# A change to a kernel

A Trainium2 kernel in raw Bass. Each change is traced through the code before it is run; then its result is given, and at the end why.

## The inputs

From the reference program:

~~~python
D_MODEL = 1024
BATCH = 1
SEQ = 256
DEPTH = 1
D_INNER = D_MODEL
M_WIDTH = D_INNER // 2
M_HEADS = 4
M_HEAD_DIM = M_WIDTH // M_HEADS
H_WIDTH = D_INNER - M_WIDTH
H_GROUPS = 8
HYENA_ORDER = 2
N_DIR = 2
CHUNK = 128
FILTER_EMB = 33
FILTER_HIDDEN = 64
N_SIN = 3
DECAY_TARGET = 1e-2
FAST_DECAY_PCT = 0.3
SLOW_DECAY_PCT = 1.5
D_FF = 4 * D_MODEL
N_GATE = 2 * N_DIR * M_HEADS
EPS = 1e-6
OFF_MQ = 0
OFF_MK = OFF_MQ + M_WIDTH
OFF_HV = OFF_MK + M_WIDTH
OFF_HX1 = OFF_HV + H_WIDTH
OFF_HX2 = OFF_HX1 + H_WIDTH
N_CONV = OFF_HX2 + H_WIDTH
OFF_MV = N_CONV
OFF_MO = OFF_MV + M_WIDTH
OFF_GATE = OFF_MO + M_WIDTH
N_IN = OFF_GATE + N_GATE
MIX_WIDTH = D_MODEL
ATTN_WIDTH = MIX_WIDTH // 2
POOL_WIDTH = MIX_WIDTH - ATTN_WIDTH
N_HEADS = 8
HEAD_DIM = ATTN_WIDTH // N_HEADS
DILATED_BRANCHES = ((128, 1), (512, 4), (2048, 16))
MAX_SPAN = 2048
Q_BLOCK = 128
POOL_WINDOWS = (2, 4, 8, 16)
POOL_GROUP = POOL_WIDTH // len(POOL_WINDOWS)
PEER_HEADS = 8
PEER_NKEYS = 128
N_MOD = 6
def setup_inputs(seed=0):
    out = dict(first_inputs(seed))
    for name, value in second_inputs(seed + 1).items():
        if name != "x":
            out[name + "_2"] = value
    return out
def setup_inputs(seed=0):
    import zlib
    import numpy as np
    out = dict(_drawn_inputs(seed))
    spreads = {}
    factors = {'b_ada_2': 7.25, 'norm1_g_2': 7.321, 'pool_scale_2': 5.168, 'norm2_g_2': 4.818}
    for name, (base, spread) in spreads.items():
        noise = np.random.default_rng([zlib.crc32(name.encode()), seed]).standard_normal(out[name].shape)
        drawn = base * np.exp(spread * noise) if base else spread * noise
        out[name] = __import__('jax').numpy.asarray(drawn.astype(out[name].dtype))
    for name, factor in factors.items():
        out[name] = (out[name] * factor).astype(out[name].dtype)
    return out
~~~

## The kernel

This version passes the check below. Parts that the changes do not touch are left out, as marked.

~~~python
import math
from contextlib import ExitStack
import numpy as np
import concourse.bass as bass
import concourse.mybir as mybir
P = 128
T = 256
TT = T // P
D = 1024
DC = D // P
FF = 4 * D
HALF = 512
HC = HALF // P
M_HEADS = 4
FILTER_EMB, FILTER_HIDDEN = 33, 64
A_HEADS, A_DIM = 8, 64
HEAD_ORDER = (0, 2, 4, 6, 1, 3, 5, 7)
BRANCHES = ((128, 1), (512, 4), (2048, 16))
WINDOWS = (2, 4, 8, 16)
PAD = 16
PEER_HEADS, NKEYS, TOPK = 8, 128, 16
SLOTS = PEER_HEADS * TOPK
GROUPS = 8
N_MOD = 6
EPS = 1e-6
NEG = -1e30
LOWEST = -3.0e38
BESIDE = 36
GROUP = 4
RING = 4
# ... lines 31 to 36 left out
AX = mybir.AxisListType
# ... lines 38 to 70 left out
class Queue:
    def __init__(self, engine, sem):
        self.engine, self.sem, self.n, self.i, self.per = engine, sem, 32, None, 0
        engine.sem_inc(sem, self.n)
    def after(self, *steps):
        for sem, value in steps:
            self.engine.wait_ge(sem, value)
    def mark(self, instruction):
        instruction.then_inc(self.sem, 1)
        self.n += 1
        return (self.sem, self.n if self.i is None else self.n + self.i * self.per)
    def enter(self, i, per):
        self.i, self.per, self.first = i, per, self.n
# ... lines 84 to 90 left out
    def before(self, nth):
        assert self.first + nth > self.per
        return (self.sem, self.i * self.per + (self.first + nth - self.per))
    def last(self):
        return (self.sem, self.n)
    def here(self, nth):
        return (self.sem, self.i * self.per + (self.first + nth))
    def last_at(self, back=0):
        return (self.sem, self.i * self.per + (self.n + back))
def build(nc, x_d, tiles_d, u_d, v_d, ada_d, cols_d, const_d, const1_d, att_d, gate_w_d, f1_d, f23_d, f4_d,
          fbias_d, poolw_d, keys_d, out_d):
    ctx = ExitStack()
    with ctx:
        def sem(name):
            return ctx.enter_context(nc.semaphore(name))
        def sb(name, shape, stack=ctx, dt=F32):
            return stack.enter_context(nc.sbuf_tensor(name, [P, *shape], dt))
        PE = Queue(nc.tensor, sem("pe_steps"))
        VE = Queue(nc.vector, sem("vector_steps"))
        SE = Queue(nc.scalar, sem("scalar_steps"))
        GP = Queue(nc.gpsimd, sem("gpsimd_steps"))
        banks = [ctx.enter_context(nc.psum_tensor(f"bank{n}", [P, 512], F32)) for n in range(8)]
        freed = {}
        def free(*numbers):
            PE.after(*(freed[b] for b in numbers if b in freed))
# ... lines 116 to 134 left out
        ident, ones = cst("ident", P), cst("ones", P)
        iota = cst("iota", P)
# ... lines 137 to 142 left out
        def load_table(function):
            n = tables[0]
            tables[0] += 1
            SE.mark(nc.scalar.activation(table_out[:, n:n + 1], eps_col, function))
# ... lines 147 to 158 left out
        def split(k, j, beside=None):
# ... lines 160 to 164 left out
            for half in range(2):
                at = slice(half * HALF, (half + 1) * HALF)
                nc.scalar.wait_ge(*used(j - 2, half))
                nc.scalar.copy(w_hi[:, k % 2, at], ring[:, k, at]).then_inc(half_rounded, 1)
# ... lines 169 to 171 left out
                nc.vector.tensor_tensor(w_lo[:, k % 2, at], ring[:, k, at], w_hi[:, k % 2, at],
                                        ALU.subtract).then_inc(half_split, 1)
# ... lines 174 to 197 left out
        def into_parts(src, at, ready):
            SE.after(*ready)
            s = SE.mark(nc.scalar.copy(h_hi[:, at:at + 2, :], src))
            VE.after(s)
            return VE.mark(nc.vector.tensor_tensor(h_lo[:, at:at + 2, :], src, h_hi[:, at:at + 2, :],
                                                   ALU.subtract))
        def linear(name, n, evict, queues, beside=None, last=False, inputs=None):
            trips = n // RING
            base = STREAM[name]
            free(*range(RING))
            def trip(i, follow=True):
                for k in range(RING):
                    j = base + i * RING + k
                    fetch(k, j, tiles_d[bass.ds(j, 1)])
                    if beside is not None and k:
                        beside(i, k - 1)
                if beside is not None:
                    beside(i, RING - 1)
                for k in range(RING):
                    j = base + i * RING + k
                    q, nth = evict.frees[k]
                    PE.after(q.before(nth))
                    if follow or k < RING - 1:
                        split((k + 1) % RING, j + 1)
                    product3(banks[k][:, 0:T], k, j, h_parts, inputs=inputs)
                    evict(k, i * RING + k, banks[k][:, 0:T], used(j))
            with nc.Fori(0, trips - last) as i:
                for q, per in queues:
                    q.enter(i, per)
                trip(i)
            if last:
                for q, per in queues:
                    q.again(trips - 1)
                trip(trips - 1, False)
            steps = [q.leave(trips) for q, _ in queues]
            for k in range(RING):
                freed[k] = evict.frees[k][0].last()
            return steps
# ... lines 236 to 248 left out
        def values(name, v_sb, scale=None):
            base = STREAM[name]
            for k in range(RING):
                fetch(k, base + k, tiles_d[base + k:base + k + 1])
            free(0, 1)
            for k in range(RING):
                split((k + 1) % RING, base + k + 1)
                for c in (2 * k, 2 * k + 1):
                    PE.after(parts_of(base + k, c % 2))
                    at = slice((c % 2) * HALF, (c % 2 + 1) * HALF)
                    for t in range(TT):
                        tokens = slice(t * P, (t + 1) * P)
                        mm = add_parts(banks[t][:, :], (h_hi[:, c, tokens], h_lo[:, c, tokens]),
                                       (w_hi[:, k % 2, at], w_lo[:, k % 2, at]), c == 0, c == DC - 1)
                    mm.then_inc(half_used, 1)
                if k < RING - 1:
                    yield None
            SE.after(used(base + RING - 1))
            for t in range(TT):
                factor = 1.0 if scale is None else scale[:, t:t + 1]
                freed[t] = SE.mark(nc.scalar.activation(v_sb[:, t, :], banks[t][:, :], ACT.Copy, scale=factor))
            yield freed[t]
        def inverse_root(summed, bank, width=D):
            SE.after(summed)
            root = freed[bank] = SE.mark(nc.scalar.activation(rstd[:, :], banks[bank][:, 0:T], ACT.Sqrt,
                                                              bias=eps_col, scale=1.0 / width))
# ... lines 275 to 288 left out
        def chunk_square(src, c, bank, ready, square=square):
# ... lines 290 to 300 left out
        def part_chunk(src, c, gain, ready, shift=None):
            SE.after(ready)
            rounded = SE.mark(nc.scalar.activation(h_hi[:, c, :], src[:, c, :], ACT.Identity,
                                                   scale=1.0 if gain is None else gain,
                                                   bias=0.0 if shift is None else shift))
# ... lines 306 to 340 left out
        with ExitStack() as one:
# ... lines 342 to 344 left out
            v_sb = sb("v_sb", [TT, HALF], one)
            og = sb("og", [HC, T], one)
            mixT = sb("mixT", [DC, T], one)
# ... lines 348 to 382 left out
            h_ready = [steps[DC // 2 - 1], steps[DC - 1]]
# ... lines 384 to 386 left out
            normed = inverse_rms(4, s)
# ... lines 388 to 411 left out
            def input_gates():
# ... lines 413 to 421 left out
                return SE.mark(nc.scalar.activation(gates[0:16, :], gates[0:16, :], ACT.Identity,
                                                    bias=col("b_gates", rows=16)))
            scaled = square
            def taps(k, at, ready):
                dst, z = cv_room[:, bass.ds(at, 1), :], scaled[:, k:k + 1, :]
                SE.after(ready)
                s = SE.mark(nc.scalar.activation(dst, z, ACT.Identity, bias=col_at("conv_b", at - 1),
                                                 scale=col_at("tap1", at - 1)))
# ... lines 430 to 461 left out
            value_tiles = values("value", v_sb, rstd_col)
# ... lines 463 to 470 left out
            def row(name):
# ... lines 472 to 474 left out
            for kind in range(4):
                bank = banks[4 + kind % 2]
# ... lines 477 to 480 left out
            v_ready = next(value_tiles)
# ... lines 482 to 591 left out
            yi = cv[:, HC:DC, :].rearrange("p (a b) n -> p a (b n)", a=TT)
            prod = sb("prod", [TT, HALF], one)
            def multiply_spectra(order, done):
                VE.after(spectra[order])
                for f in range(TT):
# ... lines 597 to 604 left out
                    s2 = VE.mark(nc.vector.tensor_tensor(yr[:, f, :], yr[:, f, :], prod[:, f, :], ALU.subtract))
                    freed[2 * f] = s2
                    VE.after(s2)
                    s3 = freed[2 * f + 1] = VE.mark(nc.vector.tensor_tensor(prod[:, f, :], im, k_n, ALU.mult))
                    VE.after(s3)
                    s4 = VE.mark(nc.vector.tensor_tensor(yi[:, f, :], yi[:, f, :], prod[:, f, :], ALU.add))
# ... lines 611 to 617 left out
            hm = mixT[:, 0:HC, :]
            def mlstm_head(h):
                scores, peaks, negms, gate = banks[4], banks[5], banks[6], banks[7]
                den = peaks
                PE.after(qk_ready, rows_ready)
                free(4, 5, 6, 7)
                for t in range(TT):
                    mm = nc.tensor.matmul(scores[:, t * T:(t + 1) * T], cv[:, 16 + h, t * P:(t + 1) * P],
# ... lines 626 to 634 left out
                for t in range(TT):
                    s = freed[5] = VE.mark(nc.vector.tensor_tensor(k_tok[:, t, :], peaks[:, :], dir_mask[:, t, :],
                                                                   ALU.add))
                    SE.after(s)
                    for d in range(2):
                        at = (d * TT + t) * M_HEADS + h
                        e = SE.mark(nc.scalar.activation(k_tok[:, t, d * T:(d + 1) * T],
                                                         k_tok[:, t, d * T:(d + 1) * T], ACT.Exp,
                                                         bias=ccol[:, at:at + 1]))
                    VE.after(e)
                    s = VE.mark(nc.vector.scalar_tensor_tensor(
                        k_tok[:, t, :].rearrange("p (d n) -> p d n", d=2),
                        scores[:, t * T:(t + 1) * T].unsqueeze(1).to_broadcast([P, 2, T]), float(P) ** -0.5,
                        k_tok[:, t, :].rearrange("p (d n) -> p d n", d=2), ALU.mult, ALU.mult))
                g = freed[6] = SE.mark(nc.scalar.activation(guard[:, :], negms[:, :], ACT.Exp))
                VE.after(used(STREAM["ogate"] + h))
                freed[7] = VE.mark(nc.vector.tensor_tensor(og[:, h, :], gate[:, 0:T], rstd[:, :], ALU.mult))
# ... lines 652 to 654 left out
                summed = PE.mark(mm)
                for t in range(TT):
                    mm = nc.tensor.matmul(scores[:, :], v_sb[:, t, h * P:(h + 1) * P], k_tok[:, t, :],
                                          start=t == 0, stop=t == TT - 1)
                nums = PE.mark(mm)
                VE.after(summed, g)
# ... lines 661 to 665 left out
                freed[5] = s
                s = VE.mark(nc.vector.reciprocal(parts[:, :], parts[:, :]))
                VE.after(s, nums)
                s = freed[4] = VE.mark(nc.vector.tensor_tensor(parts[:, :], scores[:, :], parts[:, :], ALU.mult))
                VE.after(s)
                return VE.mark(nc.vector.tensor_tensor(hm[:, h, :], parts[:, 0:T], parts[:, T:2 * T], ALU.add))
            mlstm_head(0)
            PE.after(s4)
            for t in range(TT):
                at = slice(t * P, (t + 1) * P)
                free(t)
                for n, (mat, y) in enumerate(((inv_cos, yr), (inv_sin, yi))):
# ... lines 678 to 682 left out
                z_ready = freed[t] = VE.mark(nc.vector.tensor_tensor(zx[:, 0, t, :], banks[t][:, :], zx[:, 1, t, :],
# ... lines 684 to 688 left out
            SE.after(VE.last())
            VE.after(SE.mark(nc.scalar.activation(og[:, :, :], og[:, :, :], ACT.Sigmoid)), hm_ready)
            load_table(ACT.Sqrt)
            hm_ready = VE.mark(nc.vector.tensor_tensor(hm[:, :, :], hm[:, :, :], og[:, :, :], ALU.mult))
            group_root = {"head": rows["lf"][:, 0, :], "group": rows["row_a"][:, 0, :]}
            def add_group_squares(name, bank, src, c, sq, ready):
                SE.after(ready)
                PE.after(SE.mark(nc.scalar.activation(sq[:, c, :], src[:, c, :], ACT.Square)))
                sums = c1v(name + "_sums", HC * GROUPS)[:, c * GROUPS:(c + 1) * GROUPS]
                if c == 0:
                    free(bank)
                return PE.mark(nc.tensor.matmul(banks[bank][0:GROUPS, 0:T], sums, sq[:, c, :], start=c == 0,
                                                stop=c == HC - 1))
            def inverse_roots(name, bank, summed, n):
                SE.after(summed)
                root = group_root[name][0:GROUPS, :]
                freed[bank] = SE.mark(nc.scalar.activation(root, banks[bank][0:GROUPS, 0:T], ACT.Sqrt,
                                                           bias=eps_col[0:GROUPS, :], scale=1.0 / n))
                VE.after(freed[bank])
                return VE.mark(nc.vector.reciprocal(root, root))
            def group_normalise(name, src, dst_at, room, gain_name, ready):
                PE.after(ready)
                free(room, room + 1)
                steps = []
                for c in range(HC):
                    mm = nc.tensor.matmul(banks[room + c // 2][:, (c % 2) * T:(c % 2 + 1) * T],
                                          c1v("group_rows", HC * P, GROUPS)[:, c * P:(c + 1) * P],
# ... lines 716 to 718 left out
                for b in range(2):
                    VE.after(steps[b])
                    for c in (2 * b, 2 * b + 1):
                        s = VE.mark(nc.vector.scalar_tensor_tensor(
                            mixT[:, dst_at + c, :], src[:, c, :], col(gain_name, c),
                            banks[room + b][:, (c % 2) * T:(c % 2 + 1) * T], ALU.mult, ALU.mult))
                    freed[room + b] = s
                    at = dst_at + 2 * b
                    done = into_parts(mixT[:, at:at + 2, :], at, [s])
                return done
            for c in range(HC):
                summed = add_group_squares("head", 6, hm, c, square, hm_ready)
            heads_root = inverse_roots("head", 6, summed, HALF // M_HEADS)
# ... lines 732 to 734 left out
            for c in range(HC + 1):
                if c < HC:
                    dst = banks[c][:, 0:T]
                    free(c)
                    for n, (mat, y) in enumerate(((inv_cos, yr), (inv_sin, yi))):
# ... lines 740 to 743 left out
                    freed[c] = VE.mark(nc.vector.tensor_tensor(zT[:, c, :], dst, cv[:, 8 + c, :], ALU.mult))
                    z_ready.append(freed[c])
                if c:
                    summed = add_group_squares("group", 7, zT, c - 1, scratch, z_ready[c - 1])
            heads_done = group_normalise("head", hm, 0, 4, "mlstm_norm", heads_root)
            groups_root = inverse_roots("group", 7, summed, HALF // GROUPS)
            h_ready = [heads_done, group_normalise("group", zT, HC, 0, "hyena_norm", groups_root)]
            yT = cv[:, 0:DC, :]
            clear_sumsq()
            y_ready, summed = copied_layer("out", DC, yT, squares=True, inputs=h_ready)
            VE.after(y_ready)
            normed = inverse_rms(4, summed)
            VE.after(normed)
            steps, parts, lag = [], [], 2
            for c in range(DC + lag):
                if c < DC:
                    steps.append(residual_chunk(yT, c, col("norm_mix_post", c)))
                if c >= lag:
                    parts.append(part_chunk(xT, c - lag, col("norm_mlp_pre", c - lag), steps[c - lag]))
                    summed = chunk_square(xT, c - lag, 5, steps[c - lag])
            normed = inverse_root(summed, 5)
            h_ready = [parts[DC // 2 - 1], parts[DC - 1]]
            mix_done = normed
        with ExitStack() as two:
# ... lines 768 to 777 left out
            load_table(ACT.Sqrt)
            GP.after(mix_done)
            VE.after(GP.mark(nc.gpsimd.memset(acc[:, :], 0.0)))
            begun = SE.last()
            def added(half, b):
                return VE.before(b + 1 if half else 2 * b + 2)
            def ada_load(half, i, b):
# ... lines 785 to 787 left out
                nc.sync.dma_start(ada_w[b][:, :], ada_d[bass.ds(i, 1), :, q * NQ:(q + 1) * NQ]
                                  .rearrange("a p n -> p (a n)")).then_inc(ada_loaded[b], 16)
            def ada_add(half, i, b):
# ... lines 791 to 794 left out
                VE.mark(nc.vector.scalar_tensor_tensor(dst, ada_w[b][:, :], sc[:, bass.ds(i, 1)], dst,
                                                       ALU.mult, ALU.add))
            relu = sb("relu", [RING, T], two)
            class Relu2:
                frees = [(VE, 2 * k + 1) for k in range(RING)]
                def __call__(self, k, chunk, psum, done):
                    VE.after(done, GP.before(2 * k + 2))
                    s = VE.mark(nc.vector.scalar_tensor_tensor(relu[:, k, :], psum, 0.0, rstd[:, :], ALU.max,
                                                               ALU.mult))
                    GP.after(s)
                    squared = GP.mark(nc.gpsimd.tensor_tensor(square[:, k, :], relu[:, k, :], relu[:, k, :],
                                                              ALU.mult))
                    SE.after(s)
                    rounded = SE.mark(nc.scalar.activation(ff_hi[:, bass.ds(chunk, 1), :], relu[:, k:k + 1, :],
                                                           ACT.Square))
                    GP.after(squared, rounded)
                    GP.mark(nc.gpsimd.tensor_tensor(ff_lo[:, bass.ds(chunk, 1), :], square[:, k:k + 1, :],
                                                    ff_hi[:, bass.ds(chunk, 1), :], ALU.subtract))
                    ada_add(0, VE.i, k)
            VE.after(normed)
            steps = linear("mlp_in", FF // P, Relu2(), [(SE, RING), (VE, 2 * RING), (GP, 2 * RING)],
                           lambda i, k: ada_load(0, i, k), inputs=h_ready)
            PE.after(*steps)
            VE.after(VE.last())
            clear_sumsq()
            base = STREAM["mlp_out"]
            free(4)
            with nc.Fori(0, DC) as i:
                SE.enter(i, 2)
                GP.enter(i, 1)
                VE.enter(i, RING)
                for k in range(RING):
                    fetch(k, base + i * RING + k, tiles_d[bass.ds(base + i * RING + k, 1)])
                    ada_load(1, i, k)
                PE.after(SE.before(SE.per))
                for k in range(RING):
                    j = base + i * RING + k
                    split((k + 1) % RING, j + 1)
                    product3(banks[4][:, 0:T], k, j, lambda c: (ff_hi[:, k * DC + c, :], ff_lo[:, k * DC + c, :]),
                             first=k == 0, last=k == RING - 1)
                    ada_add(1, i, k)
                SE.after(used(base + i * RING + RING - 1))
                SE.mark(nc.scalar.copy(yT[:, bass.ds(i, 1), :], banks[4][:, 0:T].unsqueeze(1)))
                add_square(0, banks[4][:, 0:T])
            y_ready = freed[4] = SE.leave(DC)
            summed = GP.leave(DC)
            acc_ready = VE.leave(DC)
            normed = inverse_rms(5, summed)
            PE.after(acc_ready)
            free(6)
            for n in range(N_MOD * DC):
                mm = nc.tensor.matmul(banks[6][:, n:n + 1], acc[:, n * P:(n + 1) * P], ones[:, 0:1], start=True,
                                      stop=True)
            mm = PE.mark(mm)
            VE.after(y_ready, normed)
            steps = []
            for c in range(DC):
                steps.append(residual_chunk(yT, c, col("norm_mlp_post", c)))
                summed = chunk_square(xT, c, 4, steps[c])
            VE.after(mm)
            freed[6] = VE.mark(nc.vector.tensor_tensor(mod[:, :], banks[6][:, 0:N_MOD * DC],
                                                       col("b_ada", 0, N_MOD * DC), ALU.add))
            VE.after(freed[6])
            VE.after(adaptive_gain("norm1", 1))
            h_ready = adaptive_parts(scratch, inverse_root(summed, 4), 0)
        with ExitStack() as three:
            qk = sb("qk", [DC, T], three)
            v_sb = sb("v2_sb", [TT, HALF], three)
            up = sb("up", [HC, PAD + T], three)
            sums = [sb(f"sums{b}", [PAD + T], three) for b in range(2)]
            mixed = sb("mixed", [HC, T], three)
            mixT = sb("mixT2", [DC, T], three)
# ... lines 867 to 875 stand in the diff
            loaded_att = load(nc.gpsimd, "att", att[:, :], att_d)
            loaded_poolw = load(nc.gpsimd, "poolw", poolw[:, :, :], poolw_d)
            padded = GP.mark(nc.gpsimd.memset(up[:, :, 0:PAD], 0.0))
            for b in range(2):
                padded = GP.mark(nc.gpsimd.memset(sums[b][:, 0:PAD], 0.0))
            (qk_ready,) = copied_layer("qk", DC, qk, inputs=h_ready)
            PE.after(qk_ready)
            base = STREAM["pool_in"]
            for k in range(RING):
                free(k)
                fetch(k, base + k, tiles_d[base + k:base + k + 1])
                split((k + 1) % RING, base + k + 1)
                product3(banks[k][:, 0:T], k, base + k, h_parts)
# ... lines 889 to 896 stand in the diff
                    dst, w = sums[n % 2], 2**n
                    s = VE.mark(nc.vector.tensor_tensor(dst[:, PAD:PAD + T], src[:, PAD:PAD + T],
                                                        src[:, PAD - w:PAD + T - w], ALU.add))
                    VE.after(s)
                    src = dst[:, :]
                at = COUNT_AT + g * T
                s = VE.mark(nc.vector.tensor_tensor(mixed[:, g, :], src[:, PAD:PAD + T], att[:, at:at + T],
                                                    ALU.mult))
# ... lines 905 to 985 stand in the diff
                    VE.after(done)
                    dst = xT[:, bass.ds(chunk, 1), :]
                    s = VE.mark(nc.vector.scalar_tensor_tensor(dst, psum.unsqueeze(1),
                                                               mod[:, bass.ds(chunk + 2 * DC, 1)], dst,
                                                               ALU.mult, ALU.add))
# ... lines 991 to 997 stand in the diff
        before_peer.close()
# ... lines 999 to 1005 stand in the diff
        left = view(112, 2 * PEER_HEADS, NKEYS)
        h_whole = view(120, DC, T)
        GP.after(h_ready[1], SE.last(), PE.last())
        loaded_keys = load(nc.gpsimd, "keys", keys[:, :, :], keys_d)
        (pq_ready,) = copied_layer("peer_q", 2 * PEER_HEADS, pq, last=True, inputs=h_ready)
        PE.after(pq_ready, loaded_keys)
        with ExitStack() as four:
            cand, pairs = score, left
            top_v = sb("top_v", [2 * PEER_HEADS, TOPK], four)
            top_i = sb("top_i", [2 * PEER_HEADS, TOPK], four, U32)
            best2 = sb("best2", [TT, PEER_HEADS, TOPK], four)
            best_i = sb("best_i", [PEER_HEADS, TOPK], four, U32)
            pos_i = sb("pos_i", [PEER_HEADS, TOPK], four, U32)
            key_f = sb("key_f", [2 * PEER_HEADS, TOPK], four)
            pos_f = sb("pos_f", [2, PEER_HEADS, TOPK], four)
            peak = sb("best_peak", [PEER_HEADS], four)
            zsum = sb("zsum", [TT, PEER_HEADS], four)
            slot2 = sb("slot2", [TT, 3, SLOTS], four)
            VE.after(pq_ready)
            whole_ready = VE.mark(nc.vector.tensor_tensor(h_whole, h_hi[:, :, :], h_lo[:, :, :], ALU.add))
            free(*range(8))
# ... lines 1027 to 1034 left out
            for t, dst in ((0, score), (1, second)):
                for g in range(4):
                    s = freed[4 * t + g] = SE.mark(nc.scalar.copy(
# ... lines 1038 to 1040 left out
            def activate(first, n, in_parts):
                base = N_TILES + first
                with nc.Fori(0, n // RING) as i:
                    SE.enter(i, RING)
                    for k in range(RING):
                        fetch(k, base + i * RING + k, u_d[bass.ds(i * RING + first + k, 1)])
                    for k in range(RING):
# ... lines 1048 to 1055 left out
                        SE.mark(nc.scalar.activation(acts[:, bass.ds(i * RING + first + k, 1), :],
                                                     banks[k][:, 0:T].unsqueeze(1), ACT.Gelu))
                return SE.leave(n // RING)
            load_table(ACT.Gelu)
            activate(0, BESIDE, False)
            whole[0] += BESIDE
            def top16(n, src, rest, values, indices, ready):
                VE.after(*ready)
                for r in range(n):
                    s = VE.mark(nc.vector.max(values(r, 0), src(r)))
                VE.after(s)
                for r in range(n):
                    VE.mark(nc.vector.max_index(indices(r, 0), values(r, 0), src(r)))
                    s = VE.mark(nc.vector.match_replace(rest(r), values(r, 0), src(r), LOWEST))
                VE.after(s)
                for r in range(n):
                    s = VE.mark(nc.vector.max(values(r, 1), rest(r)))
                VE.after(s)
                for r in range(n):
                    s = VE.mark(nc.vector.max_index(indices(r, 1), values(r, 1), rest(r)))
# ... lines 1076 to 1078 left out
            for t in range(TT):
# ... lines 1080 to 1086 left out
                first = v4[:, :, 0, :].unsqueeze(3).to_broadcast([P, PEER_HEADS, TOPK, TOPK])
                other = v4[:, :, 1, :].unsqueeze(2).to_broadcast([P, PEER_HEADS, TOPK, TOPK])
                s = VE.mark(nc.vector.tensor_tensor(cand4, first, other, ALU.add))
# ... lines 1090 to 1095 left out
                s = VE.mark(nc.vector.tensor_copy(peak[:, :].unsqueeze(2), best_v[:, :, 0:1]))
                VE.after(s)
                s = VE.mark(nc.vector.tensor_tensor(best_v, best_v,
                                                    peak[:, :].unsqueeze(2).to_broadcast([P, PEER_HEADS, TOPK]),
                                                    ALU.subtract))
                for c, (op, n) in enumerate(((ALU.logical_shift_right, 4), (ALU.bitwise_and, TOPK - 1))):
# ... lines 1102 to 1109 left out
                count = iota[:, 0:TOPK].unsqueeze(1).unsqueeze(1).to_broadcast([P, PEER_HEADS, TOPK, TOPK])
                for c in range(2):
                    place = pos_f[:, c, :, :].unsqueeze(3).to_broadcast([P, PEER_HEADS, TOPK, TOPK])
                    table = k4[:, :, c, :].unsqueeze(2).to_broadcast([P, PEER_HEADS, TOPK, TOPK])
                    s = VE.mark(nc.vector.tensor_tensor(pairs4, place, count, ALU.is_equal))
# ... lines 1115 to 1117 left out
                    s = VE.mark(nc.vector.tensor_reduce(
                        slot[:, 2 * c, :].rearrange("p (h k) -> p h k", h=PEER_HEADS), pairs4, AX.X, ALU.add))
                    VE.after(s)
            SE.after(s)
            flat = best2[:, :, :, :].rearrange("p t h k -> p (t h) k")
            s = SE.mark(nc.scalar.activation(flat, flat, ACT.Exp))
            VE.after(s)
            zs = zsum[:, :, :].rearrange("p t h -> p (t h)")
            s = VE.mark(nc.vector.tensor_reduce(zs, flat, AX.X, ALU.add))
            VE.after(s)
            s = VE.mark(nc.vector.reciprocal(zs, zs))
            VE.after(s)
            for t in range(TT):
                s = VE.mark(nc.vector.tensor_tensor(
                    slot2[:, t, 1, :].rearrange("p (h k) -> p h k", h=PEER_HEADS), best2[:, t, :, :],
                    zsum[:, t, :].unsqueeze(2).to_broadcast([P, PEER_HEADS, TOPK]), ALU.mult))
            load_table(ACT.Gelu)
            split(0, N_TILES + BESIDE)
            acts_ready = activate(BESIDE, NKEYS - BESIDE, True)
            PE.after(s)
            for t in range(TT):
                free(4 + t)
                for n in range(3):
                    mm = nc.tensor.transpose(banks[4 + t][:, n * P:(n + 1) * P], slot2[:, t, n, :], ident)
# ... lines 1142 to 1167 stand in the diff
            VE.enter(i, BODY * per)
            GP.enter(i, BODY)
            SE.enter(i, 2 * BODY)
            for b in range(BODY):
# ... lines 1172 to 1191 stand in the diff
                                                ALU.mult))
        PE.leave(trips)
        gated = VE.leave(trips)
        GP.leave(trips)
        SE.leave(trips)
        PE.after(gated)
        zeros = cst("zeros", HALF)
        for b in range(4):
            nc.tensor.matmul(banks[b][:, :], zeros[:, 0:P], zeros, start=True, stop=False, skip_group_check=True)
        base = N_TILES + NKEYS
        five.close()
        g_hi, g_lo = sb("g_hi", [2, T], dt=F32R), sb("g_lo", [2, T], dt=F32R)
        def split_acts(k, n):
            src = acts[:, bass.ds(n, 1), :]
            b = slice(k % 2, k % 2 + 1)
            nc.scalar.copy(g_hi[:, b, :], src)
            return lambda: nc.vector.tensor_tensor(g_lo[:, b, :], src, g_hi[:, b, :], ALU.subtract)
        load_table(ACT.Sqrt)
        SE.after(gated)
        VE.after(SE.mark(nc.scalar.copy(g_hi[:, 0:1, :], acts[:, 0:1, :])))
        PE.after(VE.mark(nc.vector.tensor_tensor(g_lo[:, 0:1, :], acts[:, 0:1, :], g_hi[:, 0:1, :], ALU.subtract)))
        def add_experts(i, follow=True):
            for k in range(RING):
                fetch(k, base + i * RING + k, v_d[bass.ds(i * RING + k, 1)])
# ... lines 1216 to 1220 left out
        def product_of_half_banks(k, j, gates):
            for half in range(2):
                PE.after(parts_of(j, half))
                for c in range(half * DC // 2, (half + 1) * DC // 2):
                    at = slice(c * P, (c + 1) * P)
# ... lines 1226 to 1230 left out
        with nc.Fori(0, NKEYS // RING - 1) as i:
            add_experts(i)
        add_experts(NKEYS // RING - 1, False)
# ... lines 1234 to 1238 left out
        for c in range(DC):
            x_ready = VE.mark(nc.vector.scalar_tensor_tensor(
                xT[:, c, :], banks[c // 2][:, (c % 2) * T:(c % 2 + 1) * T], mod[:, 5 * DC + c:5 * DC + c + 1],
                xT[:, c, :], ALU.mult, ALU.add))
            summed = chunk_square(xT, c, 4, x_ready, acts[:, 2 * DC:2 * DC + RING, :])
        VE.after(inverse_root(summed, 4))
# ... lines 1245 to 1253 left out
def constants():
    def pack(table, n_cols, parts):
        out = np.zeros((P, n_cols), np.float32)
        for name, a in parts.items():
            a = np.asarray(a, np.float64).astype(np.float32)
            out[:a.shape[0], table[name]:table[name] + a.shape[1]] = a
# ... lines 1260 to 1265 left out
    group = (np.arange(HALF) // (HALF // GROUPS)).reshape(HC, P)
    group_rows = (np.arange(GROUPS)[:, None] == group.reshape(-1)) * 1.0
    group_sums = np.stack([group[c][:, None] == np.arange(GROUPS) for c in range(HC)], axis=1).reshape(P, -1)
    head_sums = np.tile((np.arange(HC)[:, None] == np.arange(GROUPS) // 2).reshape(1, -1), (P, 1))
    const = pack(CONST, N_CONST, {
        "ident": np.eye(P), "ones": np.ones((P, P)),
        "iota": np.tile(lanes, (P, 1)), "eps": np.full((P, 1), EPS),
# ... lines 1273 to 1288 left out
    sin_nyq, cos_nyq, sin_a = sin.copy(), cos[:, :P].copy(), sin[:, :P].copy()
# ... lines 1290 to 1307 left out
    att = []
    for n in range(TT):
        S = (n + 1) * P
        dist = (n * P + lanes[:, None]) - np.arange(S)[None, :]
        times = sum(((dist >= 0) & (dist <= w) & (dist % d == 0)).astype(np.float64) for w, d in BRANCHES)
        kept = np.log(np.maximum(times, 1))
        for h in HEAD_ORDER:
            slope = 2.0 ** (-8.0 * (h + 1) / A_HEADS)
            att.append(np.where(times > 0, kept - slope * dist, NEG))
    counts = np.stack([1.0 / np.minimum(tok + 1, w) for w in WINDOWS])
    att.append(np.tile(counts.reshape(1, -1), (P, 1)))
    return const, const1, np.concatenate(att, axis=1).astype(np.float32)
def kernel(**inputs):
    import concourse.bacc as bacc
    from concourse.bass_utils import run_bass_kernel_spmd
    a = {k: np.asarray(v) for k, v in inputs.items()}
# ... lines 1324 to 1336 left out
    def put(name, v, rows=P):
        v = v.reshape(-1, rows).T
        cols[:rows, COLS[name]:COLS[name] + v.shape[1]] = v
# ... lines 1340 to 1351 left out
    const, const1, att = constants()
    arrays = {
        "x": a["x"][0].T.reshape(DC, P, T).transpose(1, 0, 2),
        "tiles": tiles,
        "experts_u": a["peer_u_2"][0].reshape(NKEYS, P, DC, P).transpose(0, 3, 2, 1).reshape(NKEYS, P, TILE),
        "experts_v": a["peer_v_2"][0].reshape(NKEYS, P, TILE),
        "w_ada": a["w_ada_2"][0].reshape(DC, P, N_MOD * D),
        "cols": cols, "const": const, "const1": const1, "att": att,
# ... lines 1360 to 1369 left out
    args = [nc.dram_tensor(k, v.shape, F32, kind="ExternalInput").ap() for k, v in arrays.items()]
    args.append(nc.dram_tensor("out", (P, DC, T), F32, kind="ExternalOutput").ap())
# ... lines 1372 to 1374 left out
~~~

## The check

Each version is built for the chip and then run in the instruction-level simulator with its race detector on. The run must end, and the outputs must be finite and agree with the reference within bounds. A version can fail by a data race, a semaphore race, a deadlock, NaN or inf, wrong values, a read of memory that it has not written, or a refusal by the build. The simulator fills memory that was never written with NaN and refuses most reads of bytes that still belong to an earlier tile.

## Change 1, to the kernel above

~~~diff
--- before.py
+++ after.py
@@ -867,9 +867,9 @@
             scratch = sb("scratch3", [DC, T], three)
             att = sb("att", [ATT_COLS], three)
             poolw = sb("poolw", [HC, P], three)
-            probs = sb("probs", [A_HEADS, T], three)
-            pT = sb("pT", [TT, A_HEADS, P], three)
-            stats = sb("stats", [3, A_HEADS], three)
+            probs = [sb(f"probs{t}", [A_HEADS, (t + 1) * P], three) for t in range(TT)]
+            pT = [sb(f"pT{t}", [t + 1, A_HEADS, P], three) for t in range(TT)]
+            stats = [sb(f"stats{t}", [3, A_HEADS], three) for t in range(TT)]
             memory_free = (h_ready[1], SE.last(), PE.last())
             GP.after(*memory_free)
             SE.after(h_ready[1])
@@ -889,8 +889,81 @@
                 SE.after(used(base + k))
                 up_ready = freed[k] = SE.mark(nc.scalar.copy(up[:, k, PAD:PAD + T], banks[k][:, 0:T]))
             PE.after(up_ready)
-            *_, v_ready = values("value2", v_sb)
-            VE.after(up_ready, padded, loaded_att)
+            def scores(t, first_bank):
+                S = (t + 1) * P
+                per_bank = 512 // S
+                at = A_HEADS * P * t
+                bias = att[:, at:at + A_HEADS * S].rearrange("p (h s) -> p h s", h=A_HEADS)
+                for n_bank in range(A_HEADS // per_bank):
+                    b = first_bank + n_bank
+                    free(b)
+                    for n in range(per_bank):
+                        h = HEAD_ORDER[n_bank * per_bank + n]
+                        lo = A_DIM * (h % 2)
+                        mm = nc.tensor.matmul(banks[b][:, n * S:(n + 1) * S],
+                                              qk[lo:lo + A_DIM, h // 2, t * P:(t + 1) * P],
+                                              qk[lo:lo + A_DIM, HC + h // 2, 0:S], start=True, stop=True)
+                    VE.after(PE.mark(mm))
+                    hs = slice(n_bank * per_bank, (n_bank + 1) * per_bank)
+                    s = freed[b] = VE.mark(nc.vector.scalar_tensor_tensor(
+                        probs[t][:, hs, :], banks[b][:, :].rearrange("p (h s) -> p h s", s=S), A_DIM ** -0.5,
+                        bias[:, hs, :], ALU.mult, ALU.add))
+                return s
+            def exponentials(t, ready):
+                p, st = probs[t], stats[t]
+                VE.after(ready)
+                VE.after(VE.mark(nc.vector.tensor_reduce(st[:, 0, :], p[:, :, :], AX.X, ALU.max)))
+                s = VE.mark(nc.vector.tensor_scalar(st[:, 0, :], st[:, 0, :], -1.0, None, ALU.mult))
+                SE.after(s)
+                for h in range(A_HEADS):
+                    s = SE.mark(nc.scalar.activation(p[:, h, :], p[:, h, :], ACT.Exp, bias=st[:, 0, h:h + 1],
+                                                     accum_out=st[:, 1, h:h + 1]))
+                return s
+            def divide_by_sums(t, ready):
+                p, st = probs[t], stats[t]
+                VE.after(ready)
+                VE.after(VE.mark(nc.vector.reciprocal(st[:, 2, :], st[:, 1, :])))
+                return VE.mark(nc.vector.tensor_tensor(p[:, :, :], p[:, :, :], st[:, 2, :].unsqueeze(2)
+                                                       .to_broadcast([P, A_HEADS, (t + 1) * P]), ALU.mult))
+            def transpose_probs(t, room, ready):
+                PE.after(ready)
+                for k in range(t + 1):
+                    for g in range(2):
+                        b = room[2 * k + g]
+                        free(b)
+                        for n in range(4):
+                            mm = nc.tensor.transpose(banks[b][:, n * P:(n + 1) * P],
+                                                     probs[t][:, 4 * g + n, k * P:(k + 1) * P], ident)
+                        SE.after(PE.mark(mm))
+                        freed[b] = SE.mark(nc.scalar.copy(pT[t][:, k, 4 * g:4 * g + 4, :],
+                                                          banks[b][:, :].rearrange("p (h s) -> p h s", h=4)))
+                return freed[b]
+            out_banks = (6, 7)
+            def attend(t, ready):
+                PE.after(ready)
+                for n, h in enumerate(HEAD_ORDER):
+                    lo = A_DIM * (h % 2)
+                    bank, at = banks[out_banks[h // 4]], (h // 2 % 2) * T + t * P
+                    for k in range(t + 1):
+                        mm = nc.tensor.matmul(bank[lo:lo + A_DIM, at:at + P],
+                                              v_sb[:, k, h * A_DIM:(h + 1) * A_DIM], pT[t][:, k, n, :],
+                                              start=k == 0, stop=k == t)
+                return PE.mark(mm)
+            VE.after(loaded_att)
+            value_tiles = values("value2", v_sb)
+            biased = scores(1, 2)
+            next(value_tiles)
+            exps = exponentials(1, biased)
+            next(value_tiles)
+            biased = scores(0, 2)
+            next(value_tiles)
+            normed = divide_by_sums(1, exps)
+            v_ready = next(value_tiles)
+            load_table(ACT.Exp)
+            exps = exponentials(0, biased)
+            transposed = transpose_probs(1, (0, 1, 4, 5), normed)
+            normed = divide_by_sums(0, exps)
+            VE.after(up_ready, padded)
             for g in range(HC):
                 src = up[:, g, :]
                 for n in range(g + 1):
@@ -905,81 +978,28 @@
                 VE.after(s)
                 mixed_ready = VE.mark(nc.vector.tensor_tensor(mixed[:, g, :], mixed[:, g, :],
                                                               up[:, g, PAD:PAD + T], ALU.subtract))
+            PE.after(v_ready)
+            free(*out_banks)
+            attend(1, transposed)
+            transposed = transpose_probs(0, (2, 3), normed)
+            att_done = attend(0, transposed)
+            load_table(ACT.Sqrt)
             PE.after(mixed_ready, loaded_poolw)
             for g in range(HC):
                 free(g)
-                mm = PE.mark(nc.tensor.matmul(banks[g][:, 0:T], poolw[:, g, :], mixed[:, g, :], start=True,
-                                              stop=True))
-                VE.after(mm)
+                pooled = PE.mark(nc.tensor.matmul(banks[g][:, 0:T], poolw[:, g, :], mixed[:, g, :], start=True,
+                                                  stop=True))
+                VE.after(pooled)
                 pool_ready = freed[g] = VE.mark(nc.vector.tensor_scalar(mixT[:, HC + g, :], banks[g][:, 0:T],
                                                                         col("pool_scale", g), None, ALU.mult))
+            SE.after(att_done)
+            for n, b in enumerate(out_banks):
+                s = freed[b] = SE.mark(nc.scalar.copy(mixT[:, 2 * n:2 * n + 2, :],
+                                                      banks[b][:, :].rearrange("p (a n) -> p a n", a=2)))
+                att_ready = into_parts(mixT[:, 2 * n:2 * n + 2, :], 2 * n, [s])
             for c in (HC, HC + 2):
-                pool_ready = into_parts(mixT[:, c:c + 2, :], c, [pool_ready, v_ready])
-            PE.after(pool_ready)
-            out_banks = (banks[6], banks[7])
-            free(6, 7)
-            for t in range(TT):
-                S = (t + 1) * P
-                per_bank = 512 // S
-                p = probs[:, :, 0:S]
-                bias = att[:, (A_HEADS * P if t else 0):(A_HEADS * P if t else 0) + A_HEADS * S].rearrange(
-                    "p (h s) -> p h s", h=A_HEADS)
-                for b in range(A_HEADS // per_bank):
-                    free(b)
-                    for n in range(per_bank):
-                        h = HEAD_ORDER[b * per_bank + n]
-                        lo = A_DIM * (h % 2)
-                        mm = nc.tensor.matmul(banks[b][:, n * S:(n + 1) * S],
-                                              qk[lo:lo + A_DIM, h // 2, t * P:(t + 1) * P],
-                                              qk[lo:lo + A_DIM, HC + h // 2, 0:S], start=True, stop=True)
-                    mm = PE.mark(mm)
-                    VE.after(mm)
-                    hs = slice(b * per_bank, (b + 1) * per_bank)
-                    s = VE.mark(nc.vector.scalar_tensor_tensor(
-                        p[:, hs, :], banks[b][:, :].rearrange("p (h s) -> p h s", s=S), A_DIM ** -0.5,
-                        bias[:, hs, :], ALU.mult, ALU.add))
-                    freed[b] = s
-                VE.after(s)
-                s = VE.mark(nc.vector.tensor_reduce(stats[:, 0, :], p, AX.X, ALU.max))
-                VE.after(s)
-                s = VE.mark(nc.vector.tensor_scalar(stats[:, 0, :], stats[:, 0, :], -1.0, None, ALU.mult))
-                SE.after(s)
-                for h in range(A_HEADS):
-                    s = SE.mark(nc.scalar.activation(p[:, h, :], p[:, h, :], ACT.Exp, bias=stats[:, 0, h:h + 1],
-                                                     accum_out=stats[:, 1, h:h + 1]))
-                VE.after(s)
-                s = VE.mark(nc.vector.reciprocal(stats[:, 2, :], stats[:, 1, :]))
-                VE.after(s)
-                norm = VE.mark(nc.vector.tensor_tensor(p, p, stats[:, 2, :].unsqueeze(2).to_broadcast(
-                    [P, A_HEADS, S]), ALU.mult))
-                PE.after(norm)
-                for k in range(t + 1):
-                    for g in range(2):
-                        b = 2 * k + g
-                        free(b)
-                        for n in range(4):
-                            mm = nc.tensor.transpose(banks[b][:, n * P:(n + 1) * P],
-                                                     p[:, 4 * g + n, k * P:(k + 1) * P], ident)
-                        mm = PE.mark(mm)
-                        SE.after(mm)
-                        freed[b] = SE.mark(nc.scalar.copy(pT[:, k, 4 * g:4 * g + 4, :],
-                                                              banks[b][:, :].rearrange("p (h s) -> p h s", h=4)))
-                PE.after(freed[2 * t + 1])
-                for n, h in enumerate(HEAD_ORDER):
-                    lo = A_DIM * (h % 2)
-                    bank, at = out_banks[h // 4], (h // 2 % 2) * T + t * P
-                    for k in range(t + 1):
-                        mm = nc.tensor.matmul(bank[lo:lo + A_DIM, at:at + P],
-                                              v_sb[:, k, h * A_DIM:(h + 1) * A_DIM], pT[:, k, n, :],
-                                              start=k == 0, stop=k == t)
-                att_done = PE.mark(mm)
-                SE.after(att_done)
-            load_table(ACT.Sqrt)
-            for b in range(2):
-                att_ready = freed[6 + b] = SE.mark(nc.scalar.copy(mixT[:, 2 * b:2 * b + 2, :],
-                                                   out_banks[b][:, :].rearrange("p (a n) -> p a n", a=2)))
-                att_ready = into_parts(mixT[:, 2 * b:2 * b + 2, :], 2 * b, [att_ready])
-            PE.after(att_ready)
+                pool_ready = into_parts(mixT[:, c:c + 2, :], c, [pool_ready])
+            h_ready = [att_ready, pool_ready]
             class AddGated:
                 frees = [(VE, k + 1) for k in range(RING)]
                 def __call__(self, k, chunk, psum, done):
@@ -991,7 +1011,8 @@
                     SE.after(s)
                     add_square(k, dst[:, 0, :])
             clear_sumsq()
-            x_ready, _, summed = linear("out2", DC, AddGated(), [(VE, RING), (SE, RING), (GP, RING)])
+            x_ready, _, summed = linear("out2", DC, AddGated(), [(VE, RING), (SE, RING), (GP, RING)],
+                                        inputs=h_ready)
             VE.after(x_ready, adaptive_gain("norm2", 4))
             h_ready = adaptive_parts(scratch, inverse_rms(5, summed), 3)
             SE.after(h_ready[1])
@@ -999,7 +1020,7 @@
         acts = sb("acts", [NKEYS, T])
         pq = acts[:, 0:2 * PEER_HEADS, :]
         keys = sb("keys", [2, P])
-        slotT = sb("slotT", [3, T + GROUP])
+        slotT = sb("slotT", [4, T + GROUP])
         def view(at, a, b):
             return acts[:, at:at + DC, :].rearrange("p n t -> p (n t)").rearrange("p (a b) -> p a b", a=a)
         score, second = view(96, 2 * PEER_HEADS, NKEYS), view(104, 2 * PEER_HEADS, NKEYS)
@@ -1142,26 +1163,28 @@
                 mm = PE.mark(mm)
                 VE.after(mm)
                 slots_ready = freed[4 + t] = VE.mark(nc.vector.tensor_copy(
-                    slotT[:, :, t * P:(t + 1) * P], banks[4 + t][:, 0:3 * P].rearrange("p (n k) -> p n k", n=3)))
+                    slotT[:, 0:3, t * P:(t + 1) * P], banks[4 + t][:, 0:3 * P].rearrange("p (n k) -> p n k", n=3)))
+            VE.after(slots_ready)
+            slots_ready = VE.mark(nc.vector.tensor_scalar(slotT[:, 3, 0:T], slotT[:, 1, 0:T], -1.0, None,
+                                                          ALU.mult))
         BODY = 4
         five = ctx.enter_context(ExitStack())
         hot1 = [sb(f"hot1_{b}", [GROUP, NKEYS], five) for b in range(2)]
         hot2 = [sb(f"hot2_{b}", [GROUP, NKEYS], five) for b in range(BODY)]
-        now = [sb(f"now{b}", [2, GROUP], five) for b in range(2)]
-        def gated_rows(b, at, wait_for):
-            s = VE.mark(nc.vector.tensor_copy(now[b][:, :, :], slotT[:, 0:2, bass.ds(at, GROUP)]))
-            VE.after(s, *wait_for)
-            for n in range(GROUP):
-                VE.mark(nc.vector.tensor_scalar(hot1[b][:, n, :], iota, now[b][:, 0, n:n + 1],
-                                                now[b][:, 1, n:n + 1], ALU.is_equal, ALU.mult))
+        def against_keys(row, at):
+            shape = [P, GROUP, NKEYS]
+            return (iota.unsqueeze(1).to_broadcast(shape),
+                    slotT[:, row, bass.ds(at, GROUP)].unsqueeze(2).to_broadcast(shape))
+        def one_hot(b, at, *wait_for):
+            VE.after(*wait_for)
+            return VE.mark(nc.vector.tensor_tensor(hot1[b][:, :, :], *against_keys(0, at), ALU.is_equal))
+        VE.after(VE.mark(nc.vector.memset(slotT[:, :, T:T + GROUP], 0.0)))
         GP.after(slots_ready)
+        SE.after(slots_ready)
         VE.after(slots_ready, acts_ready)
-        PE.after(acts_ready)
+        PE.after(acts_ready, one_hot(0, 0))
         free(*range(BODY))
-        gated_rows(0, 0, [])
-        VE.mark(nc.vector.memset(slotT[:, :, T:T + GROUP], 0.0))
-        VE.after(VE.last())
-        per = GROUP + 2
+        per = 2
         trips = T // (BODY * GROUP)
         with nc.Fori(0, trips) as i:
             PE.enter(i, BODY)
@@ -1172,20 +1195,21 @@
                 at = i * (BODY * GROUP) + b * GROUP
                 made1 = VE.before(BODY * per - 1) if b == 0 else VE.last_at(-1)
                 GP.after(PE.before(b + 1))
-                diff = GP.mark(nc.gpsimd.tensor_tensor(
-                    hot2[b][:, :, :], iota.unsqueeze(1).to_broadcast([P, GROUP, NKEYS]),
-                    slotT[:, 2, bass.ds(at, GROUP)].unsqueeze(2).to_broadcast([P, GROUP, NKEYS]), ALU.subtract))
+                diff = GP.mark(nc.gpsimd.tensor_tensor(hot2[b][:, :, :], *against_keys(2, at), ALU.subtract))
                 SE.after(diff)
                 SE.after(SE.mark(nc.scalar.activation(hot2[b][:, :, :], hot2[b][:, :, :], ACT.Square)))
-                made2 = SE.mark(nc.scalar.activation(hot2[b][:, :, :], hot2[b][:, :, :], ACT.Relu, scale=-1.0,
-                                                     bias=1.0))
+                for n in range(GROUP):
+                    made2 = nc.scalar.activation(hot2[b][:, n, :], hot2[b][:, n, :], ACT.Relu,
+                                                 scale=slotT[:, 3, bass.ds(at + n, 1)],
+                                                 bias=slotT[:, 1, bass.ds(at + n, 1)])
+                made2 = SE.mark(made2)
                 PE.after(made1, made2, VE.before((b + 1) * per))
                 for n in range(GROUP):
                     mm = nc.tensor.matmul(banks[b][:, n * P:(n + 1) * P], hot2[b][:, n, :], hot1[b % 2][:, n, :],
                                           start=True, stop=True)
                 ahead = PE.before(BODY) if b == 0 else PE.last_at()
                 multiplied = PE.mark(mm)
-                gated_rows((b + 1) % 2, at + GROUP, [ahead])
+                one_hot((b + 1) % 2, at + GROUP, ahead)
                 VE.after(multiplied)
                 dst = acts[:, :, bass.ds(at, GROUP)]
                 VE.mark(nc.vector.tensor_tensor(dst, banks[b][:, :].rearrange("p (n e) -> p e n", n=GROUP), dst,
~~~

### Trace

1. The diff, hunk by hunk.
   - Allocations: `probs`, `pT` and `stats` become one buffer per t.
   - Attention is split into `scores`, `exponentials`, `divide_by_sums`, `transpose_probs` and `attend`, interleaved with the `values` generator. Banks 0 to 5 get new roles and `load_table(ACT.Exp)` is added.
   - The tail drops `PE.after(pool_ready)`, `PE.after(att_ready)` and the `v_ready` argument of `into_parts`. It adds `h_ready`, passed to `linear` as `inputs`.
   - `slotT` gains row 3, holding the negated weights.
   - The expert loop drops `now`. The weight moves from `hot1` into `hot2`, and `per` goes from 6 to 2.

2. Space. Block three gains 4096 bytes in `probs`, 4096 in `pT` and 96 in `stats`. That block comes to about 80 KiB of named buffers, before the 128 KiB `acts` exists. `slotT` grows by 1040 bytes and `now` gives back 64, a net 976 during `five`. The persistent constant tables are left out, so that total cannot be formed. `table_out` takes one more column from the new `load_table`; its width is left out too.

3. Generator count. `values` yields after k=0, 1 and 2, then yields `freed[t]` last. The diff calls `next` four times, so `v_ready` is the eviction step. The `free(0, 1)` runs at the first `next`, after the `up` copies set those steps.

4. Do the score banks collide with the open value sums? `scores(1, 2)` has S=256 and per_bank=2, giving banks 2 to 5. `scores(0, 2)` has per_bank=4, giving banks 2 and 3. The value sums stay in banks 0 and 1. A start flag clears bits only in its own bank, as the Trainium skill's PSUM page says, so the open sums survive. Within one call each score bank holds heads of one parity (0,2 / 4,6 / 1,3 / 5,7 for t=1, 0,2,4,6 / 1,3,5,7 for t=0), hence one row tile; between the calls `free(b)` waits for the add that read the bank.

5. First write of `probs`, over memory of the earlier block. VectorE waits `loaded_att`, whose DMA is issued on the GpSimd queue after `GP.after(*memory_free)`. It also waits on the score matmul, behind `PE.after(qk_ready)`. That orders the older users.

6. Could the interleaving deadlock? ScalarE holds split 1, then exps(1), then split 2. exps(1) needs VectorE's reduce and negate, which need only the score adds and the split-1 subtract before them. TensorE's value products for k=1 need split 1, already ahead of exps(1). `divide_by_sums(1)` waits exps(1), queued earlier. The last `next` splits the first `out2` tile, whose fetch comes from the load stream further down; the old code had that split before its attention as well. The printed lines give the fetch no wait on attention work, though the body of `fetch` is left out. No cycle appears in what is printed.

7. Transposes. For t=1, `room` is (0,1,4,5). Banks 0 and 1 are freed by the value eviction, 4 and 5 by the adds of `scores(1)`; `free(b)` waits for each. For t=0 banks 2 and 3 are freed by `scores(0)`. The t=1 return value is the copy from bank 5, the last of four copies on ScalarE, so `attend(1)` sees all of `pT[1]`. `PE.after(v_ready)` covers `v_sb`.

8. `attend`. Each head finishes its k loop before the next start. t=1 fills columns 128 to 255 of each 256-column slot, and t=0 fills 0 to 127. Clearing bits leaves finished data in place. Even heads write partitions 0 to 63 and odd heads 64 to 127, so the full-bank copies of 6 and 7 read only written bytes. `pT[t][:, k, n, :]` uses the position in `HEAD_ORDER`, the same order in which `scores` filled `probs`.

9. Removed waits. Can `h_hi` be overwritten under the value matmuls? ScalarE waits `att_done`, a TensorE step after all value products, and matmuls complete in program order. VectorE writes `h_lo` only after that ScalarE copy. The pool half comes later on both queues, so dropping `v_ready` is covered. Pool banks 0 to 3 are freed by the transpose copies, waited by `free(g)`.

10. Does `out2` still wait for its inputs? `h_ready = [att_ready, pool_ready]` has the two-half form that `mlp_in` passes to the same `linear`. The last `att_ready` is a VectorE step later than the first pair's, so it covers chunks 0 to 3. The waiting line in `product3` is left out.

11. Expert loop counts, with F the VectorE count at entry. The memset step is F-1 and `one_hot(0, 0)` is F. Each b marks one `one_hot` and one multiply, so 8 per trip.
   - Trip 0, b=0: `VE.before(7)` is F-1, only the memset. Does TensorE read `hot1[0]` too early? `PE.after(acts_ready, one_hot(0, 0))` closes that.
   - Trip 0, b=1: the count is F+2 and `last_at(-1)` is F+1, the `one_hot` for b=1.
   - Trip 1, b=0: 8+F-1 = F+7, the `one_hot` made at b=3 of trip 0.
   - Trip 8, b=2: `VE.before(6)` is F+62, the multiply of b=2 in trip 7, so bank 2 is empty.
   - Trip 15, b=3: `one_hot` reads columns 256 to 259, zeroed by the memset that VectorE waited for.

12. Reuse of `hot1`. At b=0 `PE.before(4)` is the previous trip's last matmul, the last reader of `hot1[1]`. At b≥1 `PE.last_at()` is b-1's matmul, the last reader of `hot1[(b+1)%2]`. `hot2[b]` is guarded by `PE.before(b + 1)`.

13. ScalarE. Each b marks Square and only the last of four Relus, two in all, matching `SE.enter(i, 2 * BODY)`. Do the unmarked three finish before TensorE reads? The Trainium skill calls ScalarE's queue strict FIFO, so the last completion covers them. The Square is waited before the Relus.

14. Values and operands. Relu gets `-w·d² + w`: w at d=0, exactly 0 at |d|=1 by a single-rounding FMA, and negative beyond, because w comes from exp divided by its sum and is not negative. The product of `hot2` and `hot1` is the same weighted one-hot sum. Scale and bias are `[128, 1]` pointers with a moving start, the kind `mod[:, bass.ds(...)]` already is on VectorE; the skill's ScalarE page allows both as pointer operands. `SE.after(slots_ready)` waits for row 3, and row 1 was copied before it.

15. Reuse of block `four`'s memory by `hot1` and `hot2`. VectorE and GpSimd wait `slots_ready`, which follows the `slot2` transposes. That line orders the last readers.

16. Weighing. No fault follows from a printed line. The riskiest access is TensorE's first read of `hot1[0]` under a wait that names only the memset, closed by `PE.after(acts_ready, one_hot(0, 0))`. What stays open is unseen: the width of `table_out` and the space left for 976 bytes. The forecast is a pass.

Verdict before the run: it passes the check (chance of passing: 84 in 100).

### Result

The version passed the check.

## Why change 1 passed

A near version failed with a data race:

~~~text
RaceCondition: Single-core race (core 0)
READ(hot1_0) without proper synchronization with prior op WRITE(hot1_0) which is DVE instruction #1154, but this READ is only synchronized with DVE instructions through #1153.
Prior Instruction I-6400 : DVE TensorTensor wait:S[scalar_steps]>=443 out=[dt.float32@hot1_0_set:[[512, 128], [1, 512]]] in=[dt.float32@const_set+256:[[897, 128], [0, 4], [1, 128]], dt.float32@slotT_set:[[1040, 128], [1, 4], [0, 128]]] op=AluOpType.is_equal  update:S[vector_steps]++1
[cut]
~~~

From that version to this one:

~~~diff
--- before.py
+++ after.py
@@ -1183,7 +1183,6 @@
         SE.after(slots_ready)
         VE.after(slots_ready, acts_ready)
-        PE.after(acts_ready)
+        PE.after(acts_ready, one_hot(0, 0))
         free(*range(BODY))
-        one_hot(0, 0)
         per = 2
         trips = T // (BODY * GROUP)
~~~

The place most easily broken is TensorE's first read of `hot1[0]`. Inside the loop `made1 = VE.before(BODY * per - 1)` names, on trip 0, the step F+7-8 = F-1, where F is VectorE's count at `VE.enter`.

In the kernel before the change, `gated_rows(0, 0, [])` came first and the `memset` of the `slotT` tail last. F was then the memset and F-1 the last write of `hot1[0]`, so the formula covered it. Change 1 puts the memset first and `one_hot` second, so F-1 is the memset and F is the write. On later trips F-1+8i is the `one_hot` of b=3, so only the first trip is short by one.

`PE.after(acts_ready, one_hot(0, 0))` supplies that step. The near version calls `one_hot(0, 0)` without giving its step to TensorE. Its message fits exactly: the write of `hot1_0`, an `is_equal` on `const_set` and `slotT_set`, is DVE #1154, and the read is ordered only through #1153.

The deciding rule comes from the code's wait arithmetic and the message: a wait on an engine's steps covers a write by that engine only if it reaches the count of the write or of a later step. The Trainium skill agrees that engines are ordered only through semaphores.

The trace in hindsight. The forecast was right. Steps 11 and 16 decided it: they put the memset at F-1 and `one_hot(0, 0)` at F, and closed the gap with the line that the near version lacks. Recounted, F+7, F+1 and F+62 hold, as do columns 256 to 259 and the net 976 bytes. 

Steps 2, 6 and 10 leaned on left-out lines: the `table_out` width and remaining space, the body of `fetch` and the stream order, and the wait in `product3`. The pass settles the build's space and, for the simulator, the ordering of `h_ready` and the absence of a deadlock. Step 13's reading of strict FIFO for the three unmarked Relus also held in the simulator; a chip was not run.

To carry over. When set-up instructions before a software-pipelined loop change order, recount what the loop's "previous trip" wait names on trip 0. If it falls one step short of the first write, look for an explicit wait on that write before the loop.
